# A change to a kernel

A Trainium2 kernel in Tile. Each change is traced through the code before it is run; then its result is given, and at the end why.

## The inputs

From the reference program:

~~~python
D_MODEL = 1024
BATCH = 1
SEQ = 512
DEPTH = 1
SG_WIDTH = 512
SG_GROUPS = 8
SG_GROUP_DIM = SG_WIDTH // SG_GROUPS
CHUNK = 128
CV_WIDTH = 512
CV_KERNEL = 31
SB_HEADS = 8
SB_HEAD_DIM = 64
SB_WIDTH = SB_HEADS * SB_HEAD_DIM
Q_BLOCK = 128
N_BRANCH = 3
D_FF = 2816
FFN_KERNEL = 3
IN_COLS = 2 * SG_WIDTH + 2 * CV_WIDTH + 3 * SB_WIDTH + N_BRANCH * D_MODEL
EPS = 1e-6
D_RNN = 1024
N_RNN_BLOCKS = 8
RNN_BLOCK = D_RNN // N_RNN_BLOCKS
CONV_WIDTH = 4
LRU_C = 8.0
HEAD_DIM = 64
N_Q_HEADS = 16
N_KV_HEADS = 4
Q_PER_KV = N_Q_HEADS // N_KV_HEADS
D_ATTN = N_Q_HEADS * HEAD_DIM
D_KV = N_KV_HEADS * HEAD_DIM
WINDOW = 128
BLOCK = 128
ROPE_DIM = HEAD_DIM // 4
ROPE_THETA = 500000.0
NORM_EPS = 1e-6
OFF_RNN_X = 0
OFF_RNN_G = OFF_RNN_X + D_RNN
OFF_Q = OFF_RNN_G + D_RNN
OFF_K = OFF_Q + D_ATTN
OFF_V = OFF_K + D_KV
OFF_ATTN_G = OFF_V + D_KV
OFF_MERGE_R = OFF_ATTN_G + D_ATTN
OFF_MERGE_A = OFF_MERGE_R + D_MODEL
D_IN = OFF_MERGE_A + D_MODEL
_drawn_inputs = setup_inputs
def setup_inputs(seed=0):
    out = dict(first_inputs(seed))
    for name, value in second_inputs(seed + 1).items():
        if name != "x":
            out[name + "_2"] = value
    return out
def setup_inputs(seed=0):
    import zlib
    import numpy as np
    out = dict(_drawn_inputs(seed))
    spreads = {}
    factors = {'sg_ln_g': 4.952,
     'sg_ln_b': 4.713,
     'cv_ln_g': 2.93,
     'cv_ln_b': 3.515,
     'q_norm_g': 7.554,
     'k_norm_g': 7.9,
     'norm_g_2': 8.0,
     'conv_b_2': 5.558,
     'lru_b_a_2': 42.343,
     'lru_b_x_2': 35.286,
     'attn_sinks_2': 38.72,
     'final_norm_g_2': 8.086}
    for name, (base, spread) in spreads.items():
        noise = np.random.default_rng([zlib.crc32(name.encode()), seed]).standard_normal(out[name].shape)
        drawn = base * np.exp(spread * noise) if base else spread * noise
        out[name] = __import__('jax').numpy.asarray(drawn.astype(out[name].dtype))
    for name, factor in factors.items():
        out[name] = (out[name] * factor).astype(out[name].dtype)
    return out
~~~

## The kernel

This version passes the check below.

~~~python
from contextlib import ExitStack
import concourse.bass as bass
import concourse.tile as tile
from concourse import mybir
from concourse._compat import with_exitstack
from concourse.masks import make_identity
F32 = mybir.dt.float32
F32R = mybir.dt.float32r
BF16 = mybir.dt.bfloat16
AF = mybir.ActivationFunctionType
ALU = mybir.AluOpType
P = 128
T = 512
D = 1024
KT = D // P
NT = T // P
NFF = 22
EPS = 1e-6
NEG = -1e30
CONV_LATE = 600
URGENT = 300
CH = 8
C_U, C_V, C_P, C_G = 0, 512, 1024, 1536
C_Q, C_K, C_VV, C_GATE = 2048, 2560, 3072, 3584
B_U, B_GR, B_Q, B_K, B_V, B_GA, B_MR, B_MA = 0, 1024, 2048, 3072, 3328, 3584, 4608, 5632
def _tile_cols(base, m):
    return list(range(base + m * P, base + (m + 1) * P))
def _head_perm(base, m):
    kvp, j = divmod(m, 4)
    h0, h1 = (2 * kvp) * 4 + j, (2 * kvp + 1) * 4 + j
    return [base + h0 * 64 + e for e in range(64)] + [base + h1 * 64 + e for e in range(64)]
def weight_plan():
    plan = []
    def rows(k):
        return list(range(k * P, (k + 1) * P))
    def add(name, ks, cols):
        for k in ks:
            plan.append((name, rows(k), cols))
    K8, K4 = range(8), range(4)
    for base in (C_V, C_VV):
        for k in K8:
            for m in range(4):
                add("w_in", [k], _tile_cols(base, m))
    for m in range(4):
        add("w_in", K8, _tile_cols(C_G, m))
        add("w_in", K8, _tile_cols(C_P, m))
    for base in (C_U, C_Q, C_K):
        for m in range(4):
            add("w_in", K8, _tile_cols(base, m))
    for br, nm in enumerate(("w_a_out", "w_b_out")):
        for m in range(8):
            add("w_in", K8, _tile_cols(C_GATE + br * D, m))
            add(nm, K4, _tile_cols(0, m))
        for m in range(8 if br == 0 else 0):
            add("w_in", K8, _tile_cols(C_GATE + 2 * D, m))
    for m in range(8):
        add("w_c_out", K4, _tile_cols(0, m))
    for m in range(8):
        add("w_out", K8, _tile_cols(0, m))
    for m in range(NFF):
        add("w_up", K8, _tile_cols(0, m))
        add("w_up", K8, _tile_cols(0, m + NFF))
    for m in range(8):
        add("w_down", range(NFF), _tile_cols(0, m))
    for k in K8:
        for m in range(2):
            add("w_in_2", [k], _tile_cols(B_V, m))
    for m in range(2):
        add("w_in_2", K8, _tile_cols(B_K, m))
    for base in (B_Q, B_GA):
        for m in range(8):
            add("w_in_2", K8, _head_perm(base, m))
    for m in range(9):
        if m < 8:
            add("w_in_2", K8, _tile_cols(B_U, m))
            add("w_in_2", K8, _tile_cols(B_GR, m))
        if m > 0:
            plan.append(("lru_w_a_2", m - 1, None))
            plan.append(("lru_w_x_2", m - 1, None))
    for m in range(8):
        add("w_in_2", K8, _tile_cols(B_MR, m))
        add("w_rnn_out_2", K8, _tile_cols(0, m))
    for m in range(8):
        add("w_in_2", K8, _tile_cols(B_MA, m))
        for k in K8:
            plan.append(("w_attn_out_2", _head_perm(0, k), _tile_cols(0, m)))
    for m in range(8):
        add("w_o_2", K8, _tile_cols(0, m))
    return plan
N_CHUNK = len(weight_plan()) // CH
_PRM = [
    ("ln1_g", 8), ("b_gate", 24), ("cv_w", 124), ("cv_b", 4), ("cv_ln_g", 4), ("cv_ln_b", 4),
    ("q_norm_g", 1), ("k_norm_g", 1), ("ln2_g", 8), ("ffn_conv_w", 132), ("ffn_conv_b", 44),
    ("norm_g_2", 8), ("conv_w_2", 32), ("conv_b_2", 8), ("lru_b_a_2", 8), ("lru_b_x_2", 8),
    ("lru_lambda_2", 8), ("final_norm_g_2", 8),
]
PO, _n = {}, 0
for _k, _c in _PRM:
    PO[_k] = _n
    _n += _c
N_PRM = _n
@with_exitstack
def tile_hybrid_two_block(ctx, tc, xT, wts, prm_d, row_d, sgw_d, rope_d, sink_d, out):
    nc = tc.nc
    V, A, G, PE = nc.vector, nc.scalar, nc.gpsimd, nc.tensor
    const = ctx.enter_context(tc.tile_pool(name="const", bufs=1))
    wp = ctx.enter_context(tc.tile_pool(name="wp", bufs=3))
    pm = ctx.enter_context(tc.tile_pool(name="pm", bufs=4, space=bass.MemoryType.PSUM))
    cnt = [0]
    def nm(s):
        cnt[0] += 1
        return f"{s}{cnt[0]}"
    def bank(tag="mm"):
        return pm.tile([P, 512], F32, tag=tag, name=nm(tag))
    raw, conv = {}, {}
    def w_load(c):
        if c < N_CHUNK and c not in raw:
            raw[c] = wp.tile([P, CH * P], F32, tag="raw", bufs=2, name=f"raw{c}")
            if c == 0:
                for q in (slice(0, 512), slice(512, 1024)):
                    nc.sync.dma_start(out=raw[c][:, q], in_=wts[c][:, q])
            else:
                nc.sync.dma_start(out=raw[c], in_=wts[c])
    def w_split(c):
        if c < N_CHUNK and c not in conv:
            w_load(c)
            if c < N_CHUNK - 5:
                h = wp.tile([P, CH * P], F32R, tag="wh", name=f"wh{c}")
                l = wp.tile([P, CH * P], F32R, tag="wl", name=f"wl{c}")
            else:
                g = grp()
                h, l = (g[:, q : q + 2].rearrange("p a b -> p (a b)") for q in (0, 2))
            step = 512 if c == 0 else CH * P
            for o in range(0, CH * P, step):
                if c == 0 and o == 0:
                    V.tensor_copy(out=h[:, o : o + step], in_=raw[c][:, o : o + step])
                else:
                    A.copy(out=h[:, o : o + step], in_=raw[c][:, o : o + step])
                V.tensor_tensor(
                    out=l[:, o : o + step], in0=raw[c][:, o : o + step],
                    in1=h[:, o : o + step].bitcast(F32), op=ALU.subtract,
                )
            conv[c] = (h, l)
    wpos = [0]
    def take(n, width=P):
        res = []
        for _ in range(n * P // width):
            c, o = divmod(wpos[0], CH)
            if o == 0 or not res:
                for cc in range(c, c + 3):
                    w_split(cc)
                for cc in range(c, c + 5):
                    w_load(cc)
            h, l = conv[c]
            res.append((h[:, o * P : o * P + width], l[:, o * P : o * P + width]))
            wpos[0] += width // P
        return res
    lanes, clk = {"a": [], "b": []}, {"t": 0, "credit": 0.0, "rate": 1.0, "a": 2, "b": 1}
    def add_bg(gen, lane="a"):
        task = [gen, 0, lane]
        lanes[lane].append(task)
        return task
    def step(task):
        cost, delay = next(task[0], (0, None))
        if delay is None:
            lanes[task[2]].remove(task)
        else:
            task[1] = clk["t"] + delay
        clk["credit"] -= cost
    def tick():
        clk["t"] += 1
        clk["credit"] = min(clk["credit"] + clk["rate"], 2 * clk["rate"] + 1)
        while clk["credit"] > 0:
            todo = [x for k in lanes for x in lanes[k][: clk[k]] if x[1] <= clk["t"]]
            if not todo:
                break
            step(todo[0])
    def finish(*tasks):
        for task in tasks:
            while task in lanes[task[2]]:
                step(task)
    spool = ctx.enter_context(tc.tile_pool(name="sums", bufs=1))
    dp = ctx.enter_context(tc.tile_pool(name="dram", bufs=1, space=bass.MemoryType.DRAM))
    spill = [dp.tile([P, T], F32, name=f"spill{m}") for m in range(KT)]
    prm = const.tile([P, N_PRM], F32, name="prm")
    n0 = PO["b_gate"]
    prm0 = const.tile([P, n0], F32, name="prm0")
    A.dma_start(out=prm0, in_=prm_d[:, 0:n0])
    S2 = spool.tile([P, T], F32, name="S2")
    warm = S2[:, 0 : T // 2].bitcast(BF16)
    V.memset(warm, 0.0)
    zero = const.tile([P, 1], F32, name="zero")
    V.memset(zero, 0.0)
    A.activation(S2[:, T - 1 : T], zero, AF.Identity)
    onesD = const.tile([P, P], F32, name="onesD")
    V.memset(onesD, 1.0 / D)
    onesDr = const.tile([P, P], F32R, name="onesDr")
    V.tensor_copy(out=onesDr, in_=onesD)
    ident = const.tile([P, P], F32, name="ident")
    make_identity(nc, ident)
    eps = const.tile([P, 8], F32, name="eps")
    for i in range(8):
        V.memset(eps[:, i : i + 1], (i + 1) * EPS)
    gp = ctx.enter_context(tc.tile_pool(name="gp", bufs=14))
    def grp(dt=F32R):
        return gp.tile([P, 4, T], dt, tag="g", name=nm("g"))
    class Area:
        def __init__(self, name, **bufs):
            self.es = ExitStack()
            self.pool = self.es.enter_context(tc.tile_pool(name=name, bufs=1, reuse_waits="tile"))
            self.bufs = bufs
        def tile(self, shape, dt=F32, tag="t"):
            return self.pool.tile(shape, dt, tag=tag, bufs=self.bufs[tag], name=nm(tag))
        def tmp(self, dt=F32):
            return self.tile([P, T], dt)
        def close(self):
            self.es.close()
    area = [None]
    def tmp(dt=F32):
        return area[0].tmp(dt)
    def urgent():
        return tc.high_priority(offset=URGENT)
    def pr(name, i=0):
        c = PO[name] + i
        return prm0[:, c : c + 1] if c < n0 else prm[:, c : c + 1]
    def split(src, h, l, eng="a"):
        if eng == "a":
            A.copy(out=h, in_=src)
        else:
            V.tensor_copy(out=h, in_=src)
        V.tensor_tensor(out=l, in0=src, in1=h.bitcast(F32), op=ALU.subtract)
    def mm3(ps, l, r, start, stop):
        (lh, ll), (rh, rl) = l, r
        PE.matmul(ps, lhsT=lh, rhs=rh, start=start, stop=False)
        PE.matmul(ps, lhsT=lh, rhs=rl, start=False, stop=False)
        PE.matmul(ps, lhsT=ll, rhs=rh, start=False, stop=stop)
    def project(acts, n=None, tag="mm"):
        n = n or len(acts)
        ps = bank(tag)
        w = take(n)
        for k in range(n):
            mm3(ps, w[k], acts[k], k == 0, k == n - 1)
            if k % 4 == 3:
                tick()
        return ps
    def split_eps(src, h, l, times=1):
        A.activation(h, src, AF.Identity, bias=eps[:, times - 1 : times])
        V.scalar_tensor_tensor(
            out=l, in0=src, scalar=times * EPS, in1=h.bitcast(F32), op0=ALU.add, op1=ALU.subtract
        )
    def rsqrt(y, v, scale=1.0, tag="t"):
        A.activation(y, v, AF.Abs_reciprocal_sqrt, scale=scale)
        t = area[0].tile([P, v.shape[-1]], F32, tag)[0 : v.shape[0]]
        V.scalar_tensor_tensor(out=t, in0=y, scalar=-0.5 * scale, in1=y, op0=ALU.mult, op1=ALU.mult)
        V.tensor_tensor(out=t, in0=t, in1=v, op=ALU.mult)
        V.scalar_tensor_tensor(out=y, in0=t, scalar=1.5, in1=y, op0=ALU.add, op1=ALU.mult)
    def mean_sq(S, tok=False, tag="aux", times=8):
        n = S.shape[-1]
        sh, sl = tmp(F32R)[:, 0:n], tmp(F32R)[:, 0:n]
        if times:
            split_eps(S, sh, sl, times)
        else:
            split(S, sh, sl)
        ps = bank(tag)[:, 0:n]
        PE.matmul(ps, lhsT=onesDr, rhs=sh, start=True, stop=False)
        PE.matmul(ps, lhsT=onesDr, rhs=sl, start=False, stop=True)
        if not tok:
            return ps, None
        pt = bank(tag)
        for i in range(NT):
            c = slice(i * P, (i + 1) * P)
            PE.matmul(pt[:, 2 * i : 2 * i + 2], lhsT=sh[:, c], rhs=onesDr[:, 0:2], start=True, stop=False)
            PE.matmul(pt[:, 2 * i : 2 * i + 2], lhsT=sl[:, c], rhs=onesDr[:, 0:2], start=False, stop=True)
        return ps, pt
    def rms_r(ps):
        y = tmp()[:, 0 : ps.shape[-1]]
        rsqrt(y, ps)
        return y
    def rms_tok(pt):
        y = area[0].tile([P, 2 * NT], F32, "s")
        rsqrt(y, pt[:, 0 : 2 * NT], tag="s")
        return y
    def columns(R, tag="aux"):
        ps = bank(tag)
        for i in range(NT):
            PE.transpose(ps[:, i * P : (i + 1) * P], R[:, i * P : (i + 1) * P], ident)
        y = area[0].tile([P, NT], F32, "s")
        V.tensor_copy(out=y, in_=ps[:, 0:T:P])
        return y
    def scaled_parts(x, g, h, l):
        first = A.activation(h, x, AF.Identity, scale=g)
        V.scalar_tensor_tensor(
            out=l, in0=x, scalar=g, in1=h.bitcast(F32), op0=ALU.mult, op1=ALU.subtract
        )
        return first
    def pieces(hs, ls):
        return [(hs[k // 4][:, k % 4], ls[k // 4][:, k % 4]) for k in range(4 * len(hs))]
    def split_all(srcs):
        res = pieces([grp() for _ in srcs], [grp() for _ in srcs])
        for k, (h, l) in enumerate(res):
            split(srcs[k // 4][:, k % 4], h, l)
        return res
    def accumulate_sq(S, x, first):
        if first:
            A.activation(S, x, AF.Square)
        else:
            sq = tmp()[:, 0 : x.shape[-1]]
            A.activation(sq, x, AF.Square)
            V.tensor_tensor(out=S, in0=S, in1=sq, op=ALU.add)
    area[0] = Area("b1", t=15, s=6, B=4, stat=1, sel=1, selb=1, zeros=1)
    ps = bank("aux")
    for _ in range(8):
        PE.matmul(ps, lhsT=warm[:, 0:P], rhs=warm, start=True, stop=True)
    xs = [grp(F32), grp(F32)]
    for k in range(KT):
        nc.sync.dma_start(out=xs[k // 4][:, k % 4], in_=xT[k])
        if k < 2:
            w_load(k)
    nc.sync.dma_start(out=prm[:, n0:], in_=prm_d[:, n0:])
    xs = [xs[k // 4][:, k % 4] for k in range(KT)]
    xgH, xgL = [grp(), grp()], [grp(), grp()]
    xg = pieces(xgH, xgL)
    S = tmp()
    hH, hL = [grp(), grp()], [grp(), grp()]
    hh = pieces(hH, hL)
    vv = grp(F32)
    rt = {}
    def normed():
        ps, pt = mean_sq(S, tok=True)
        rt["tok"] = rms_tok(pt)
        R0 = rms_r(ps)
        for j in range(KT):
            hf = tmp()
            V.scalar_tensor_tensor(
                out=hf, in0=xs[j], scalar=pr("ln1_g", j), in1=R0, op0=ALU.mult, op1=ALU.mult
            )
            split(hf, *hh[j])
    for k in range(2):
        first = scaled_parts(xs[k], pr("ln1_g", k), *xg[k])
        with tc.issue_after(first.ins):
            if k == 0:
                w_split(0)
            accumulate_sq(S, xs[k], k == 0)
    pvs = []
    for which in range(2):
        pv = [bank(("mm", "aux")[which]) for _ in range(NT)]
        pvs.append(pv)
        for k in range(KT):
            (w,) = take(4, 512)
            cols = [slice(t * P, (t + 1) * P) for t in range(NT)]
            if which == 0 and k == 0:
                for i, (a, b) in enumerate(((0, 0), (0, 1), (1, 0))):
                    for t in range(NT):
                        PE.matmul(pv[t], lhsT=xg[k][a][:, cols[t]], rhs=w[b], start=i == 0, stop=False)
            else:
                for t in range(NT):
                    mm3(pv[t], (xg[k][0][:, cols[t]], xg[k][1][:, cols[t]]), w, k == 0, k == KT - 1)
            if which == 0 and k + 2 < KT:
                scaled_parts(xs[k + 2], pr("ln1_g", k + 2), *xg[k + 2])
                accumulate_sq(S, xs[k + 2], False)
            if which == 0 and k == KT - 1:
                normed()
    sgw = grp(F32)[:, 0:2].rearrange("p a b -> p (a b)")
    nc.sync.dma_start(out=sgw, in_=sgw_d)
    row = grp(F32)[:, 0:3].rearrange("p a b -> p (a b)")
    nc.sync.dma_start(out=row, in_=row_d)
    st = area[0].tile([P, 4 * NT], F32, "stat")
    vs = grp(F32)
    for t in range(NT):
        A.activation(
            vs[:, t], pvs[0][t], AF.Gelu_apprx_tanh, scale=rt["tok"][:, 2 * t : 2 * t + 1],
            accum_out=st[:, t : t + 1],
        )
    for t in range(NT):
        r = rt["tok"][:, 2 * t : 2 * t + 1]
        A.activation(vv[:, t], pvs[1][t], AF.Identity, scale=r)
    def sg_norm():
        for g in range(8):
            c = slice(g * P, (g + 1) * P)
            G.affine_select(
                out=sgw[:, c], in_=sgw[:, c], compare_op=ALU.is_ge, fill=0.0, base=0,
                pattern=[[1, P]], channel_multiplier=-1,
            )
        V.tensor_scalar(out=st[:, 0:NT], in0=st[:, 0:NT], scalar1=1.0 / 512, scalar2=None, op0=ALU.mult)
        for t in range(NT):
            v = vs[:, t]
            V.tensor_scalar(out=v, in0=v, scalar1=st[:, t : t + 1], scalar2=None, op0=ALU.subtract)
            sq = tmp()
            A.activation(sq, v, AF.Square, accum_out=st[:, NT + t : NT + t + 1])
            yield 0.4, 0
        rs = st[:, 2 * NT : 3 * NT]
        V.tensor_scalar(
            out=st[:, NT : 2 * NT], in0=st[:, NT : 2 * NT], scalar1=1.0 / 512, scalar2=EPS, op0=ALU.mult, op1=ALU.add
        )
        rsqrt(rs, st[:, NT : 2 * NT], tag="s")
        yield 0.5, 0
        for t in range(NT):
            v = vs[:, t]
            V.scalar_tensor_tensor(
                out=v, in0=v, scalar=rs[:, t : t + 1], in1=row[:, 0:T], op0=ALU.mult, op1=ALU.mult
            )
            V.tensor_tensor(out=v, in0=v, in1=row[:, T : 2 * T], op=ALU.add)
            yield 1.3, 0
    norm_task = add_bg(sg_norm())
    cin, acc = grp(F32), grp(F32)
    def conv31(i):
        c, a = cin[:, i], acc[:, i]
        A.activation(a, c, AF.Identity, scale=pr("cv_w", 30 * 4 + i), bias=pr("cv_b", i))
        with tc.high_priority(offset=-CONV_LATE):
            for d in range(1, 31):
                V.scalar_tensor_tensor(
                    out=a[:, d:T], in0=c[:, 0 : T - d], scalar=pr("cv_w", (30 - d) * 4 + i), in1=a[:, d:T],
                    op0=ALU.mult, op1=ALU.add,
                )
    clk.update(rate=1.6)
    for i in range(4):
        ps = project(hh)
        sg = tmp()
        A.activation(sg, ps, AF.Sigmoid)
        ps = project(hh)
        V.tensor_tensor(out=cin[:, i], in0=sg, in1=ps, op=ALU.mult)
        conv31(i)
    us = grp(F32)
    for m in range(4):
        ps = project(hh)
        A.activation(us[:, m], ps, AF.Gelu_apprx_tanh)
    finish(norm_task)
    ya4 = grp(F32)
    def sg_mix():
        pss = [bank("aux") for _ in range(4)]
        for m in range(4):
            for c in range(NT):
                for e in range(2):
                    g = 2 * m + e
                    PE.matmul(
                        pss[m][e * 64 : e * 64 + 64, c * P : (c + 1) * P], lhsT=vs[:, c, g * 64 : g * 64 + 64],
                        rhs=sgw[:, g * P : (g + 1) * P], start=True, stop=True,
                    )
        for m in range(4):
            ya = ya4[:, m].rearrange("p (c t) -> p c t", c=NT)
            bs = row[:, 2 * T + m * P : 2 * T + (m + 1) * P].unsqueeze(1).to_broadcast([P, NT, P])
            V.tensor_tensor(out=ya, in0=pss[m].rearrange("p (c t) -> p c t", c=NT), in1=bs, op=ALU.add)
            V.tensor_tensor(out=ya4[:, m], in0=ya4[:, m], in1=us[:, m], op=ALU.mult)
            yield 1.3, 0
    mix_task = add_bg(sg_mix())
    selD = tmp()
    V.memset(selD, 0.0)
    for j in range(4):
        V.memset(selD[0:64, 10 * j : 10 * j + 1], 1.0 / 64)
        V.memset(selD[64:128, 10 * j + 1 : 10 * j + 2], 1.0 / 64)
    sel = area[0].tile([P, 32], F32R, "sel")
    V.tensor_copy(out=sel, in_=selD[:, 0:32])
    selB = area[0].tile([P, 4, P], F32R, "selb")
    zeros = area[0].tile([P, T], F32, "zeros")
    V.memset(zeros, 0.0)
    selBf = tmp()
    V.memset(selBf, 0.0)
    for base in (0, 32):
        blk = selBf[base : base + 8]
        V.memset(blk, 1.0)
        blk = blk.rearrange("p (a b) -> p a b", a=4)
        G.affine_select(
            out=blk, in_=blk, compare_op=ALU.is_ge, fill=0.0, base=0, pattern=[[P, 4], [1, P]],
            channel_multiplier=-64,
        )
        G.affine_select(
            out=blk, in_=blk, compare_op=ALU.is_ge, fill=0.0, base=63, pattern=[[-P, 4], [-1, P]],
            channel_multiplier=64,
        )
    V.tensor_copy(out=selB, in_=selBf.rearrange("p (a b) -> p a b", a=4))
    def qk_norm(f, gname, scale):
        parts = []
        for j in range(4):
            sq = tmp()
            A.activation(sq, f[:, j], AF.Square)
            sh, sl = tmp(F32R), tmp(F32R)
            split_eps(sq, sh, sl)
            parts.append((sh, sl))
            yield 1.02, 0
            if j % 2 == 1:
                yield 0, 2
                if j == 1:
                    pss = bank("aux")
                for i in (j - 1, j):
                    s8 = sel[:, 8 * i : 8 * i + 8]
                    PE.matmul(pss[0:8], lhsT=s8, rhs=parts[i][0], start=i == 0, stop=False)
                    PE.matmul(pss[0:8], lhsT=s8, rhs=parts[i][1], start=False, stop=i == 3)
        r2 = tmp(F32R)
        A.copy(out=r2, in_=zeros)
        with urgent():
            y = tmp()
            rsqrt(y[0:8], pss[0:8])
            if scale != 1.0:
                V.tensor_scalar(out=y[0:8], in0=y[0:8], scalar1=scale, scalar2=None, op0=ALU.mult)
            A.copy(out=r2[0:8], in_=y[0:8])
            V.tensor_tensor(out=r2[32:40], in0=y[0:8], in1=r2[0:8].bitcast(F32), op=ALU.subtract)
        yield 3.5, 5
        for j in range(4):
            ps = bank("aux")
            PE.matmul(ps, lhsT=selB[:, j], rhs=r2, start=True, stop=True)
            V.scalar_tensor_tensor(
                out=f[:, j], in0=f[:, j], scalar=pr(gname), in1=ps, op0=ALU.mult, op1=ALU.mult
            )
            yield 0.66, 0
    fq, fk = grp(F32), grp(F32)
    heads, ready = [], []
    def queue_heads():
        yield from qk_norm(fq, "q_norm_g", 0.125)
        while len(ready) < 2:
            yield 0, 1
        yield from qk_norm(fk, "k_norm_g", 1.0)
        heads.extend(add_bg(attention(m)) for m in range(4))
    for f in (fq, fk):
        for m in range(4):
            A.copy(out=f[:, m], in_=project(hh))
        ready.append(f)
        if f is fq:
            qk_task = add_bg(queue_heads())
    def high_low(f, r, o, g):
        A.copy(out=g[r], in_=f[r])
        V.tensor_tensor(out=g[o], in0=f[r], in1=g[r].bitcast(F32), op=ALU.subtract)
    def low_high(g, r, o, g2):
        A.copy(out=g2[o], in_=g[r].bitcast(F32))
        A.copy(out=g2[r], in_=g[o].bitcast(F32))
    yc = []
    offs = [0, 128, 384, 768]
    def attention(m):
        Bs = [area[0].tile([P, 1280], F32, "B") for _ in range(2)]
        for tiles in (((3,), (2, 0)), ((1,),)):
            z = {}
            for blocks in tiles:
                pss, c0 = [bank("aux") for _ in range(2)], 0
                for i in blocks:
                    cx = (i + 1) * P
                    for e in range(2):
                        r = slice(e * 64, e * 64 + 64)
                        z[i, e] = pss[e][:, c0 : c0 + cx]
                        PE.matmul(
                            z[i, e], lhsT=fq[r, m, i * P : cx], rhs=fk[r, m, 0:cx], start=True, stop=True
                        )
                    c0 += cx
            for i, e in z:
                cx = (i + 1) * P
                qs = slice(i * P, cx)
                F, R = tmp(), tmp()
                Bi = Bs[e][:, offs[i] : offs[i] + cx]
                A.activation(F[:, 0:cx], z[i, e], AF.Sigmoid, scale=-1.0)
                A.activation(Bi, z[i, e], AF.Sigmoid)
                for x, fill in ((F[:, qs], 1.0), (Bi[:, qs], 0.0)):
                    G.affine_select(
                        out=x, in_=x, compare_op=ALU.is_gt, fill=fill, base=0, pattern=[[-1, P]],
                        channel_multiplier=1,
                    )
                V.tensor_tensor_scan(
                    out=R[:, 0:cx][:, ::-1], data0=F[:, 0:cx][:, ::-1], data1=zero.to_broadcast([P, cx]),
                    initial=1.0, op0=ALU.mult, op1=ALU.add,
                )
                V.tensor_tensor(out=Bi[:, 0 : cx - 1], in0=Bi[:, 0 : cx - 1], in1=R[:, 1:cx], op=ALU.mult)
                yield 0.2 + 0.27 * (i + 1), 0
        yield 0, 1
        parts = {}
        for j in range(NT):
            n = (NT - j) * P
            for e in range(2):
                ps = bank("aux")
                for i in range(j, NT):
                    PE.transpose(
                        ps[:, (i - j) * P : (i - j + 1) * P],
                        Bs[e][:, offs[i] + j * P : offs[i] + (j + 1) * P], ident,
                    )
                parts[j, e] = tmp()[:, 0:n]
                if e == 0:
                    A.copy(out=parts[j, e], in_=ps[:, 0:n])
                else:
                    V.tensor_copy(out=parts[j, e], in_=ps[:, 0:n])
            yield 0.1 + 0.13 * (NT - j), 1
        po = bank("aux")
        for j in range(NT):
            for e in range(2):
                PE.matmul(
                    po[e * 64 : e * 64 + 64, j * P : T], lhsT=vv[:, j, m * P + e * 64 : m * P + e * 64 + 64],
                    rhs=parts[j, e], start=j == 0, stop=j == NT - 1,
                )
        if not yc:
            yc.append(grp(F32))
        A.copy(out=yc[0][:, m], in_=po)
        yield 0, 0
    def cv_norm():
        def mean2(tiles, times):
            s = tmp()
            V.tensor_tensor(out=s, in0=tiles[0], in1=tiles[1], op=ALU.add)
            V.tensor_tensor(out=s, in0=s, in1=tiles[2], op=ALU.add)
            V.tensor_tensor(out=s, in0=s, in1=tiles[3], op=ALU.add)
            return mean_sq(s, times=times)[0]
        ts = [acc[:, i] for i in range(4)]
        ps = mean2(ts, 0)
        yield 4.08, 0
        for i in range(4):
            V.scalar_tensor_tensor(out=ts[i], in0=ps, scalar=-2.0, in1=ts[i], op0=ALU.mult, op1=ALU.add)
        sqs = []
        for i in range(4):
            sqs.append(tmp())
            A.activation(sqs[i], ts[i], AF.Square)
        yield 2.4, 0
        ps = mean2(sqs, 4)
        r = tmp()
        rsqrt(r, ps, 2.0)
        yield 8.16, 0
        for i in range(4):
            V.tensor_tensor(out=ts[i], in0=ts[i], in1=r, op=ALU.mult)
            sg = tmp()
            A.activation(sg, ts[i], AF.Sigmoid, scale=pr("cv_ln_g", i), bias=pr("cv_ln_b", i))
            V.tensor_scalar(
                out=ts[i], in0=ts[i], scalar1=pr("cv_ln_g", i), scalar2=pr("cv_ln_b", i),
                op0=ALU.mult, op1=ALU.add,
            )
            V.tensor_tensor(out=ts[i], in0=ts[i], in1=sg, op=ALU.mult)
            yield 1.6, 0
    finish(mix_task)
    mg = [grp(F32), grp(F32)]
    mg = [mg[m // 4][:, m % 4] for m in range(KT)]
    clk.update(rate=1.7)
    def gate(m, br, sg):
        A.activation(sg, project(hh), AF.Sigmoid, bias=pr("b_gate", br * 8 + m))
        return sg
    for br, y in enumerate((ya4, acc)):
        if br == 1:
            finish(cv_task)
        ys = split_all([y])
        for m in range(KT):
            sg = gate(m, br, tmp())
            ps = project(ys)
            if br == 0:
                V.tensor_tensor(out=mg[m], in0=sg, in1=ps, op=ALU.mult)
            else:
                V.tensor_tensor(out=sg, in0=sg, in1=ps, op=ALU.mult)
                V.tensor_tensor(out=mg[m], in0=mg[m], in1=sg, op=ALU.add)
        if br == 0:
            cv_task = add_bg(cv_norm(), "b")
            sgs = [grp(F32), grp(F32)]
            sgs = [gate(m, 2, sgs[m // 4][:, m % 4]) for m in range(KT)]
    finish(qk_task)
    finish(*heads)
    ys = split_all(yc)
    mgs = pieces([grp(), grp()], [grp(), grp()])
    for m in range(KT):
        ps = project(ys)
        V.tensor_tensor(out=sgs[m], in0=sgs[m], in1=ps, op=ALU.mult)
        V.tensor_tensor(out=mg[m], in0=mg[m], in1=sgs[m], op=ALU.add)
        split(mg[m], *mgs[m])
    area[0].close()
    area[0] = Area("ffn", t=12, s=6, g=3)
    def residual(ps, res, x, g, parts, S, m, scale=None):
        V.tensor_tensor(out=x, in0=ps, in1=res, op=ALU.add)
        scaled_parts(x, g, *parts)
        accumulate_sq(S, x, m == 0)
    X = [grp(F32), grp(F32)]
    X = [X[m // 4][:, m % 4] for m in range(KT)]
    xg = pieces([grp(), grp()], [grp(), grp()])
    S = tmp()
    xres = []
    for m in range(KT):
        x = tmp()
        nc.sync.dma_start(out=x, in_=xT[m])
        ps = project(mgs)
        residual(ps, x, X[m], pr("ln2_g", m), xg[m], S, m)
    with urgent():
        R1 = rms_r(mean_sq(S)[0])
    h2 = pieces([grp(), grp()], [grp(), grp()])
    def norm2():
        for k in range(KT):
            hf = tmp()
            V.scalar_tensor_tensor(
                out=hf, in0=X[k], scalar=pr("ln2_g", k), in1=R1, op0=ALU.mult, op1=ALU.mult
            )
            split(hf, *h2[k])
            yield 1.3, 0
    norm_task = add_bg(norm2())
    clk.update(rate=0.7)
    EARLY = 4
    ffs = []
    def up_conv(m, early):
        y, a = project(xg if early else h2), tmp()
        if early:
            ps, y = y, tmp()
            V.tensor_tensor(out=y, in0=ps, in1=R1, op=ALU.mult)
        A.activation(a, y, AF.Identity, scale=pr("ffn_conv_w", 88 + m), bias=pr("ffn_conv_b", m))
        for d in (1, 2):
            V.scalar_tensor_tensor(
                out=a[:, d:T], in0=y[:, 0 : T - d], scalar=pr("ffn_conv_w", (2 - d) * 44 + m), in1=a[:, d:T],
                op0=ALU.mult, op1=ALU.add,
            )
        return a
    cur = []
    for m in range(NFF):
        if m == EARLY:
            finish(norm_task)
        a = up_conv(m, m < EARLY)
        A.activation(a, a, AF.Silu)
        b = up_conv(m + NFF, m < EARLY)
        V.tensor_tensor(out=a, in0=a, in1=b, op=ALU.mult)
        if not cur:
            ng = len(ffs) // 2
            cur = [area[0].tile([P, 4, T], F32R, "g") if ng < 3 else grp()]
            cur = [cur[0][:, q] for q in range(4)]
        h, l = cur.pop(0), cur.pop(0)
        split(a, h, l)
        ffs.append((h, l))
    xg3 = pieces([grp(), grp()], [grp(), grp()])
    S = S2
    for m in range(KT):
        ps = project(ffs)
        residual(ps, X[m], X[m], pr("norm_g_2", m), xg3[m], S, m)
        nc.sync.dma_start(out=spill[m], in_=X[m])
    area[0].close()
    area[0] = Area("b2", t=12, s=24, v=1, vd=1, p=4, u=6, rope=2, mask=1, sink=1, s8=3)
    VV = area[0].tile([P, NT, 256], F32, "v")
    pv = [bank("aux") for _ in range(NT)]
    for k in range(KT):
        (w,) = take(2, 256)
        for t in range(NT):
            c = slice(t * P, (t + 1) * P)
            mm3(pv[t][:, 0:256], (xg3[k][0][:, c], xg3[k][1][:, c]), w, k == 0, k == KT - 1)
    cos, sin = area[0].tile([P, T], F32, "rope"), area[0].tile([P, T], F32, "rope")
    nc.sync.dma_start(out=cos, in_=rope_d[0])
    nc.sync.dma_start(out=sin, in_=rope_d[1])
    sink = area[0].tile([P, 16], F32, "sink")
    nc.sync.dma_start(out=sink, in_=sink_d)
    mask = area[0].tile([P, 3, P], F32, "mask")
    V.memset(mask, 0.0)
    for i, (w, fill) in enumerate(((-1, 8 * NEG), (-1, 1.0), (1, 1.0))):
        G.affine_select(
            out=mask[:, i], in_=mask[:, i], compare_op=ALU.is_ge, fill=fill, base=0, pattern=[[w, P]],
            channel_multiplier=-w,
        )
    with urgent():
        R2 = rms_r(mean_sq(S, tag="mm")[0])
        V.tensor_tensor(out=cos, in0=cos, in1=R2, op=ALU.mult)
        V.tensor_tensor(out=sin, in0=sin, in1=R2, op=ALU.mult)
    lam = prm[:, PO["lru_lambda_2"] : PO["lru_lambda_2"] + 8]
    sp4, hb = area[0].tile([P, 8], F32, "s8"), area[0].tile([P, 16], F32, "s8")
    def softplus():
        def s8():
            return area[0].tile([P, 8], F32, "s")
        ab, e, z, w, q = s8(), s8(), s8(), s8(), s8()
        V.tensor_scalar(out=ab, in0=lam, scalar1=-1.0, scalar2=None, op0=ALU.mult)
        V.tensor_tensor(out=ab, in0=ab, in1=lam, op=ALU.min)
        A.activation(e, ab, AF.Exp)
        V.tensor_scalar(out=z, in0=e, scalar1=2.0, scalar2=None, op0=ALU.add)
        V.reciprocal(out=z, in_=z)
        V.tensor_tensor(out=z, in0=z, in1=e, op=ALU.mult)
        V.tensor_tensor(out=w, in0=z, in1=z, op=ALU.mult)
        V.tensor_scalar(out=q, in0=w, scalar1=1.0 / 19, scalar2=1.0 / 17, op0=ALU.mult, op1=ALU.add)
        for d in (15, 13, 11, 9, 7, 5, 3, 1):
            V.tensor_tensor(out=q, in0=q, in1=w, op=ALU.mult)
            V.tensor_scalar(out=q, in0=q, scalar1=1.0 / d, scalar2=None, op0=ALU.add)
        V.tensor_tensor(out=q, in0=q, in1=z, op=ALU.mult)
        V.tensor_scalar(out=q, in0=q, scalar1=8.0, scalar2=None, op0=ALU.mult)
        V.tensor_scalar(out=sp4, in0=lam, scalar1=-4.0, scalar2=0.0, op0=ALU.mult, op1=ALU.max)
        V.tensor_tensor(out=sp4, in0=sp4, in1=q, op=ALU.add)
        V.tensor_scalar(
            out=hb, in0=prm[:, PO["lru_b_a_2"] : PO["lru_b_a_2"] + 16], scalar1=0.5, scalar2=None, op0=ALU.mult
        )
    softplus()
    h3 = pieces([grp(), grp()], [grp(), grp()])
    def norm3():
        for k in range(KT):
            hf = tmp()
            V.scalar_tensor_tensor(
                out=hf, in0=X[k], scalar=pr("norm_g_2", k), in1=R2, op0=ALU.mult, op1=ALU.mult
            )
            split(hf, *h3[k])
            yield 1.3, 0
    norm_task = add_bg(norm3())
    clk.update(rate=0.70)
    def rope(ps):
        f, sh = tmp(), tmp()
        V.stream_shuffle(sh, ps, [i + 8 if i < 8 else i - 8 if i < 16 else i for i in range(32)])
        V.tensor_tensor(out=f, in0=ps, in1=cos, op=ALU.mult)
        V.tensor_tensor(out=sh, in0=sh, in1=sin, op=ALU.mult)
        V.tensor_tensor(out=f, in0=f, in1=sh, op=ALU.add)
        return f
    lo, hi = slice(0, 64), slice(64, 128)
    KS = [grp(), grp()]
    for kvp in range(2):
        f = rope(project(xg3))
        if kvp == 0:
            rtok = columns(R2, "mm")
        for e, (r, o) in enumerate(((lo, hi), (hi, lo))):
            high_low(f, r, o, KS[kvp][:, 2 * e])
            low_high(KS[kvp][:, 2 * e], r, o, KS[kvp][:, 2 * e + 1])
    for t in range(NT):
        A.activation(VV[:, t], pv[t][:, 0:256], AF.Identity, scale=rtok[:, t : t + 1])
    VD = area[0].tile([P, NT - 1, 256], F32, "vd")
    V.tensor_tensor(out=VD, in0=VV[:, 0 : NT - 1], in1=VV[:, 1:NT], op=ALU.subtract)
    ya = []
    def window_attention(kvp, n):
        nk = P if n == 0 else 2 * P
        qs = slice(n * P, (n + 1) * P)
        ks = slice((n + 1) * P - nk, (n + 1) * P)
        prs = []
        for e in range(2):
            kv = 2 * kvp + e
            S4 = area[0].tile([P, 4, P], F32, "p")
            prs.append(S4)
            m4, nm4, es, sm = (area[0].tile([P, 4], F32, "s") for _ in range(4))
            per = T // nk
            for j0 in range(0, 4, per):
                ps = bank("aux")
                for d in range(per):
                    z, q = ps[:, d * nk : (d + 1) * nk], QS[kv][:, j0 + d, qs]
                    PE.matmul(z, lhsT=q, rhs=KS[kvp][:, 2 * e, ks], start=True, stop=False)
                    PE.matmul(z, lhsT=q, rhs=KS[kvp][:, 2 * e + 1, ks], start=False, stop=True)
                z = ps.rearrange("p (d k) -> p d k", d=per)
                x = S4[:, j0 : j0 + per]
                if n == 0:
                    V.tensor_tensor(out=x, in0=z, in1=mask[:, 0:1].to_broadcast([P, 4, P]), op=ALU.add)
                else:
                    A.copy(out=x, in_=z[:, :, P:nk])
                    V.copy_predicated(x, mask[:, 1:2].bitcast(mybir.dt.int32).to_broadcast([P, 2, P]), z[:, :, 0:P])
                yield 0.5, 0
            V.tensor_reduce(out=m4, in_=S4, axis=mybir.AxisListType.X, op=ALU.max)
            sk = sink[:, kv * 4 : kv * 4 + 4]
            V.scalar_tensor_tensor(out=m4, in0=m4, scalar=0.125, in1=sk, op0=ALU.mult, op1=ALU.max)
            V.tensor_scalar(out=nm4, in0=m4, scalar1=-1.0, scalar2=None, op0=ALU.mult)
            V.tensor_tensor(out=es, in0=sk, in1=m4, op=ALU.subtract)
            A.activation(es, es, AF.Exp)
            for j in range(4):
                A.activation(
                    S4[:, j], S4[:, j], AF.Exp, scale=0.125, bias=nm4[:, j : j + 1], accum_out=sm[:, j : j + 1]
                )
            yield 0.95, 1
            V.tensor_tensor(out=sm, in0=sm, in1=es, op=ALU.add)
            V.reciprocal(out=sm, in_=sm)
            V.tensor_tensor(out=S4, in0=S4, in1=sm.unsqueeze(2).to_broadcast([P, 4, P]), op=ALU.mult)
            yield 0.9, e
        own, prev = [tmp(), tmp()], []
        for e in range(2):
            ps = bank("aux")
            for j in range(4):
                PE.transpose(ps[:, j * P : (j + 1) * P], prs[e][:, j], ident)
            A.copy(out=own[e], in_=ps)
            if n > 0:
                prev.append(tmp())
                V.tensor_tensor(
                    out=prev[e].rearrange("p (a b) -> p a b", a=4), in0=ps.rearrange("p (a b) -> p a b", a=4),
                    in1=mask[:, 2:3].to_broadcast([P, 4, P]), op=ALU.mult,
                )
        yield 1.4 if n else 0.1, 2
        po = bank("aux")
        sums = [(VV[:, n], own)] + ([(VD[:, n - 1], prev)] if n else [])
        for i, (v, w) in enumerate(sums):
            for e in range(2):
                f = kvp * P + e * 64
                PE.matmul(
                    po[e * 64 : e * 64 + 64], lhsT=v[:, f : f + 64], rhs=w[e], start=i == 0, stop=i == len(sums) - 1
                )
        y = ya[kvp][:, :, qs]
        V.scalar_tensor_tensor(
            out=y, in0=po.rearrange("p (a b) -> p a b", a=4), scalar=0.5, in1=y, op0=ALU.mult, op1=ALU.mult
        )
        yield 0.66, 5
    def silu2(ps, out):
        t = tmp()
        A.activation(t, ps, AF.Tanh, scale=0.5)
        V.scalar_tensor_tensor(out=out, in0=t, scalar=1.0, in1=ps, op0=ALU.add, op1=ALU.mult)
    QS = [grp() for _ in range(4)]
    for kvp in range(2):
        for j in range(4):
            f = rope(project(xg3))
            high_low(f, lo, hi, QS[2 * kvp][:, j])
            high_low(f, hi, lo, QS[2 * kvp + 1][:, j])
    finish(norm_task)
    clk.update(rate=1.05)
    units = []
    for kvp in range(2):
        ya.append(grp(F32))
        for j in range(4):
            silu2(project(h3), ya[kvp][:, j])
        units += [add_bg(window_attention(kvp, n)) for n in range(NT)]
    yr = [grp(F32), grp(F32)]
    def lru(m, u, uh, ul):
        ps, pi = project([(uh, ul)]), project([(uh, ul)])
        t, i, v = tmp(), tmp(), tmp()
        A.activation(t, ps, AF.Tanh, scale=0.5, bias=hb[:, m : m + 1])
        A.activation(i, pi, AF.Tanh, scale=0.5, bias=hb[:, 8 + m : 9 + m])
        V.tensor_scalar(out=t, in0=t, scalar1=1.0, scalar2=sp4[:, m : m + 1], op0=ALU.add, op1=ALU.mult)
        a = tmp()
        A.activation(a, t, AF.Exp, scale=-1.0)
        A.activation(t, t, AF.Tanh)
        V.tensor_tensor(out=v, in0=a, in1=a, op=ALU.mult)
        V.scalar_tensor_tensor(out=v, in0=v, scalar=1.0, in1=t, op0=ALU.add, op1=ALU.mult)
        V.scalar_tensor_tensor(out=i, in0=i, scalar=1.0, in1=u, op0=ALU.add, op1=ALU.mult)
        return m, a, v, i
    def recurrence(pair):
        for m, a, v, i in pair:
            A.activation(v, v, AF.Sqrt, scale=1.0 / 16)
        for m, a, v, i in pair:
            V.tensor_tensor(out=v, in0=v, in1=i, op=ALU.mult)
            V.tensor_tensor_scan(out=a, data0=a, data1=v, initial=0.0, op0=ALU.mult, op1=ALU.add)
            y = yr[m // 4][:, m % 4]
            V.tensor_tensor(out=y, in0=y, in1=a, op=ALU.mult)
    late, pair = None, []
    clk.update(rate=0.40)
    for m in range(9):
        if m < 8:
            ps = project(h3)
            with urgent():
                u = area[0].tile([P, T], F32, "u")
                A.activation(u, ps, AF.Identity, scale=pr("conv_w_2", 24 + m), bias=pr("conv_b_2", m))
                for d in (1, 2, 3):
                    V.scalar_tensor_tensor(
                        out=u[:, d:T], in0=ps[:, 0 : T - d], scalar=pr("conv_w_2", (3 - d) * 8 + m), in1=u[:, d:T],
                        op0=ALU.mult, op1=ALU.add,
                    )
                uh, ul = area[0].tile([P, T], F32R, "u"), area[0].tile([P, T], F32R, "u")
                split(u, uh, ul)
            silu2(project(h3), yr[m // 4][:, m % 4])
        if late:
            pair.append(lru(*late))
            if len(pair) == 2:
                recurrence(pair)
                pair = []
        late = (m, u, uh, ul)
    clk.update(rate=1.65)
    mg = [grp(F32), grp(F32)]
    mg = [mg[m // 4][:, m % 4] for m in range(KT)]
    for br in range(2):
        if br == 1:
            finish(*units)
        ys = split_all(yr if br == 0 else ya)
        if br == 1:
            mgs = pieces([grp(), grp()], [grp(), grp()])
        for m in range(KT):
            t = tmp()
            A.activation(t, project(h3), AF.Tanh, scale=0.5)
            ps = project(ys)
            if br == 0:
                V.scalar_tensor_tensor(out=mg[m], in0=t, scalar=1.0, in1=ps, op0=ALU.add, op1=ALU.mult)
            else:
                V.scalar_tensor_tensor(out=t, in0=t, scalar=1.0, in1=ps, op0=ALU.add, op1=ALU.mult)
                V.tensor_tensor(out=mg[m], in0=mg[m], in1=t, op=ALU.add)
                split(mg[m], *mgs[m])
    X = [grp(F32), grp(F32)]
    for m in range(KT):
        nc.sync.dma_start(out=X[m // 4][:, m % 4], in_=spill[m])
    ws = [take(KT) for _ in range(KT)]
    S, whole = tmp(), 5
    steps = [(m, slice(0, T)) for m in range(whole)]
    steps += [(m, c) for c in (slice(0, T // 2), slice(T // 2, T)) for m in range(whole, KT)]
    for m, c in steps:
        ps = bank()[:, c]
        for k in range(KT):
            mm3(ps, ws[m][k], (mgs[k][0][:, c], mgs[k][1][:, c]), k == 0, k == KT - 1)
        x = X[m // 4][:, m % 4, c]
        V.scalar_tensor_tensor(out=x, in0=ps, scalar=0.5, in1=x, op0=ALU.mult, op1=ALU.add)
        if m < KT - 1:
            accumulate_sq(S[:, c], x, m == 0)
        else:
            sq = tmp()[:, c]
            A.activation(sq, x, AF.Square)
        V.tensor_scalar(out=x, in0=x, scalar1=pr("final_norm_g_2", m), scalar2=None, op0=ALU.mult)
        if m == KT - 2:
            sh, sl = tmp(F32R)[:, c], tmp(F32R)[:, c]
            split_eps(S[:, c], sh, sl, 8)
        if m < KT - 1:
            continue
        ps = bank("aux")[:, c]
        PE.matmul(ps, lhsT=onesDr, rhs=sh, start=True, stop=False)
        PE.matmul(ps, lhsT=onesDr, rhs=sl, start=False, stop=False)
        PE.matmul(ps, lhsT=onesD, rhs=sq, start=False, stop=True)
        with urgent():
            R3 = rms_r(ps)
        for m in range(0, KT, 2):
            y = area[0].tile([P, 2, T // 2], F32)
            x = X[m // 4][:, m % 4 : m % 4 + 2, c]
            V.tensor_tensor(out=y, in0=x, in1=R3.unsqueeze(1).to_broadcast([P, 2, T // 2]), op=ALU.mult)
            (nc.sync if m % 4 else A).dma_start(out=out[m : m + 2, :, c].rearrange("a p t -> p a t"), in_=y)
    area[0].close()
    assert wpos[0] == CH * N_CHUNK
def _pack(inp):
    import numpy as np
    f32 = np.float32
    a = {k: np.asarray(v) for k, v in inp.items()}
    w = np.empty((N_CHUNK, P, CH, P), f32)
    for i, (name, r, c) in enumerate(weight_plan()):
        src = a[name][0]
        w[i // CH, :, i % CH] = src[r] if c is None else src[r[0] : r[-1] + 1, c[0] : c[-1] + 1] if (
            r[-1] - r[0] == P - 1 and c[-1] - c[0] == P - 1
        ) else src[np.ix_(r, c)]
    cols = []
    for name, n in _PRM:
        v = a[name].reshape(-1)
        v = np.concatenate([v, v]) if v.size == 64 else v
        cols.append(v.reshape(n, P).T)
    def wide(v):
        return np.broadcast_to(v.reshape(1, -1), (P, v.size))
    sgb = np.repeat(a["sg_b"][0].reshape(4, 2, P), 64, axis=1).transpose(1, 0, 2).reshape(P, 4 * P)
    row = np.concatenate([wide(a["sg_ln_g"]), wide(a["sg_ln_b"]), sgb], axis=1)
    pos = np.arange(T, dtype=f32)
    inv = f32(500000.0) ** (-np.arange(0, 16, 2, dtype=f32) / f32(16))
    ang = (pos[:, None] * inv[None, :]).astype(f32)
    co, si = np.cos(ang).T.astype(f32), np.sin(ang).T.astype(f32)
    cos, sin = np.ones((P, T), f32), np.zeros((P, T), f32)
    for b in (0, 64):
        cos[b : b + 8] = cos[b + 8 : b + 16] = co
        sin[b : b + 8] = -si
        sin[b + 8 : b + 16] = si
    arrays = dict(
        xT=a["x"][0].T.reshape(KT, P, T), wts=w.reshape(N_CHUNK, P, CH * P), prm=np.concatenate(cols, axis=1),
        row=row, sgw=a["sg_w"][0].transpose(2, 0, 1).reshape(P, 8 * P), rope=np.stack([cos, sin]),
        sink=wide(a["attn_sinks_2"]),
    )
    return {k: np.ascontiguousarray(v, dtype=f32) for k, v in arrays.items()}
def kernel(**inputs):
    import concourse.bacc as bacc
    import numpy as np
    from concourse.bass_utils import run_bass_kernel_spmd
    arrays = {f"in_{k}": v for k, v in _pack(inputs).items()}
    nc = bacc.Bacc("TRN2", target_bir_lowering=False, num_devices=1)
    args = {
        k[3:]: nc.dram_tensor(k, v.shape, mybir.dt.from_np(v.dtype), kind="ExternalInput").ap()
        for k, v in arrays.items()
    }
    out = nc.dram_tensor("out", (KT, P, T), F32, kind="ExternalOutput").ap()
    with tile.TileContext(nc) as tc:
        tile_hybrid_two_block(
            tc, args["xT"], args["wts"], args["prm"], args["row"], args["sgw"], args["rope"], args["sink"], out
        )
    r = run_bass_kernel_spmd(nc, [arrays], core_ids=[0])
    got = r.results[0]["out"]
    return np.ascontiguousarray(got.reshape(D, T).T).reshape(1, T, D)
~~~

## The check

Each version is built for the chip and then run in the instruction-level simulator with its race detector on. The run must end, and the outputs must be finite and agree with the reference within bounds. A version can fail by a data race, a semaphore race, a deadlock, NaN or inf, wrong values, a read of memory that it has not written, or a refusal by the build. The simulator fills memory that was never written with NaN and refuses most reads of bytes that still belong to an earlier tile. Tile gives a tile its slot at its first write; tiles of one tag take their slots in the order in which the code first writes them, while other ready work may be reordered; a deadlock over slots is found when the kernel is built. The race detector takes semaphore waits and drains, with what follows from them, as order. Queue order serves between TensorE's matmuls and transposes, except in the row-tile case below; on another engine it does not order a compute instruction's write after an earlier compute instruction's read, whatever the distance. It also counts as data races, when nothing orders them, two engines on one PSUM bank and 32-partition quadrant, reads included; two matmuls from different row tiles of one tiling mode into one bank and quadrant; and two Pool instructions in which different Q7 cores both read or both write the same 16 partitions, the cores being counted from each operand's start partition. A wait on an engine's compute instruction covers its earlier compute instructions. Most reads of SBUF or PSUM bytes last written under another tensor's name are refused, padding included.

## Change 1, to the kernel above

~~~diff
--- before.py
+++ after.py
@@ -524,28 +524,37 @@
         A.copy(out=g2[r], in_=g[o].bitcast(F32))
     yc = []
     offs = [0, 128, 384, 768]
+    shared = {}
+    def scores(banks, m, i, c0):
+        cx = (i + 1) * P
+        z = [ps[:, c0 : c0 + cx] for ps in banks]
+        for e in range(2):
+            r = slice(e * 64, e * 64 + 64)
+            PE.matmul(z[e], lhsT=fq[r, m, i * P : cx], rhs=fk[r, m, 0:cx], start=True, stop=True)
+        return z
     def attention(m):
         Bs = [area[0].tile([P, 1280], F32, "B") for _ in range(2)]
-        for tiles in (((3,), (2, 0)), ((1,),)):
+        for blocks in ((3, 2, 0), (1,)):
             z = {}
-            for blocks in tiles:
-                pss, c0 = [bank("aux") for _ in range(2)], 0
-                for i in blocks:
-                    cx = (i + 1) * P
-                    for e in range(2):
-                        r = slice(e * 64, e * 64 + 64)
-                        z[i, e] = pss[e][:, c0 : c0 + cx]
-                        PE.matmul(
-                            z[i, e], lhsT=fq[r, m, i * P : cx], rhs=fk[r, m, 0:cx], start=True, stop=True
-                        )
-                    c0 += cx
-            for i, e in z:
+            if blocks[0] == 3:
+                one, two = ([bank("aux") for _ in range(2)] for _ in range(2))
+                z[3] = scores(one, m, 3, 0)
+                z[2] = scores(two, m, 2, 0)
+                z[0] = scores(two, m, 0, 384)
+            elif m % 2 == 0:
+                both = [bank("aux") for _ in range(2)]
+                z[1], shared[m + 1] = scores(both, m, 1, 0), scores(both, m + 1, 1, 256)
+            else:
+                while m not in shared:
+                    yield 0, 1
+                z[1] = shared.pop(m)
+            for i, e in ((i, e) for i in z for e in range(2)):
                 cx = (i + 1) * P
                 qs = slice(i * P, cx)
                 F, R = tmp(), tmp()
                 Bi = Bs[e][:, offs[i] : offs[i] + cx]
-                A.activation(F[:, 0:cx], z[i, e], AF.Sigmoid, scale=-1.0)
-                A.activation(Bi, z[i, e], AF.Sigmoid)
+                A.activation(F[:, 0:cx], z[i][e], AF.Sigmoid, scale=-1.0)
+                A.activation(Bi, z[i][e], AF.Sigmoid)
                 for x, fill in ((F[:, qs], 1.0), (Bi[:, qs], 0.0)):
                     G.affine_select(
                         out=x, in_=x, compare_op=ALU.is_gt, fill=fill, base=0, pattern=[[-1, P]],
~~~

### Trace

**Step 1. Hunk by hunk.**
- `shared = {}` is a Python dict carrying PSUM views from one generator to another.
- `scores(banks, m, i, c0)` emits two matmuls for block row `i` of head pair `m`, into columns `c0 : c0+(i+1)*128` of two given banks, with e=0 on partitions 0-63 of `fq`/`fk` and e=1 on 64-127.
- `one, two` are four tag "aux" banks, now requested together. z[3] goes to `one`; z[2] and z[0] go to `two` at columns 0 and 384.
- For even m, `both` is two "aux" banks holding z[1] of m at 0 and of m+1 at 256. Odd m pops `shared`.
- The reader loop uses `z[i][e]` with i outer and e inner.

**Step 2. Shapes and indices.** z[3] is 512 columns wide, z[2] is 0:384, z[0] is 384:512, z[1] is 0:256 and the shared one 256:512. Each fits a 2 KiB bank of 512 fp32. The reader order is (3,0),(3,1),(2,0),(2,1),(0,0),(0,1), then (1,0),(1,1). This gives the same set of blocks, each with its own columns and the same `offs`.

**Step 3. Are the operands of m+1 ready when m emits its matmuls?** `heads.extend(...)` runs only after both `qk_norm` generators have ended, and these rewrite all four `fq[:, j]` and `fk[:, j]`. The early read therefore follows its writers in the code, and Tile tracks the dependency.

**Step 4. Flags and row tiles in a shared bank.** `both[0]` receives only e=0 matmuls and `both[1]` only e=1, so no bank sees two row tiles. Each matmul is complete in itself with `start=True`, on disjoint columns. As the Trainium skill states for PSUM, `first_mm` clears bits and not data, so the second write leaves z[1] of m intact. Sigmoid reads against the later matmul in one bank are serialized by Tile. No race here.

**Step 5. Can the `while m not in shared` loop spin for ever?** Head 0 precedes head 1 in lane a, and `todo[0]` prefers it. Head 0 has no delay before it fills `shared[1]`. In `finish`, head 0 ends first. The loop closes.

**Step 6. How long are the `both` slots held?** Pool `pm` has `bufs=4`, so "aux" has four slots. The last reader of `both` is the head 1 pair (1,0),(1,1), which comes after head 1's own six readers of the first group. Until then two of the four slots are occupied. Question: can everything between be served by the two that remain?

The code order needs the clock. Heads begin during the gate projections, with `rate=1.7` and lane a allowing two tasks. From the queueing of q/k there are dozens of ticks before `finish(*heads)`: 8 for fk, 24 for branch 0, 16 for the extra gates and 24 for branch 1. The q/k norms cost about 20 credits in all plus some delays, so heads 0 and 1 do run from `tick()`.

- Head 0 runs group (3,2,0) and then (1,), always with delay 0, so head 1 does not enter.
- Then `yield 0, 1` sets head 0 to tick t+1 at cost 0. Credit is still positive, so the loop picks head 1, whose ready time is 0.
- Head 1's first step emits the matmuls into `one` and `two`, then the reads for (3,0), and yields 1.28.
- Credit is capped at 2*1.7+1 = 4.4. Head 1's first group costs 2*1.28 + 2*1.01 + 2*0.47 = 5.52. Even from the cap, 4.4−1.28−1.28−1.01−1.01 is below zero, so the (0,e) reads are not emitted in this tick.
- At the next tick with credit, head 0 is `todo[0]` and emits its j=0 transposes: `ps = bank("aux")`, then `parts[j, e] = tmp()[:, 0:n]` written from `ps` by `A.copy` for e=0 and by `V.tensor_copy` for e=1.
- Only afterwards does head 1 emit its remaining F = `tmp()` writes.

**Step 7. Slots by hand in that order.** The "aux" first-write order is both0, both1, one0, one1, two0, two1, then head 0's ps(0,0). The tag "t" first-write order is F/R of head 1's emitted readers, then parts(0,0), then parts(0,1), then F of head 1's next reader.

Take the smallest case, where only (3,0) was emitted. both0/1 hold two slots and one0/one1 the other two. The (3,0) sigmoids free one0, and two0 takes it. two1 needs one1, whose readers are the (3,1) sigmoids; the first of them writes F(3,1). F(3,1) must be first written after parts(0,0) in tag "t". parts(0,0) is copied from ps(0,0), which must be first written after two1. The ring is two1 → F(3,1) → parts(0,0) → ps(0,0) → two1.

**Step 8. Do the larger cases escape?** With (3,0) and (3,1) emitted, both `one` banks free and two0/two1 take them. ps(0,0) then needs two0, two1 or `both` released. two0 needs the (0,0) reader and two1 the (0,1) reader; both write F tiles placed after parts(0,0). `both` needs readers later still. The same holds with (2,0) and (2,1) emitted. Every credit value ends in the ring.

**Step 9. Does the spare count of tag "t" help?** There are 15 slots, but the block is on order of first write, not on space. Reordering other ready work does not let F pass parts(0,0) within its tag.

**Step 10. Does the version before the change meet the same ring?** There `both` did not outlive head 0, so all four slots came free for head 1's `one` and `two`. After (3,0), one0's bank was free for ps(0,0), and its reads had been emitted already. The long hold of `both` is what removes that free bank.

**Step 11. Weighing.** Shapes, data readiness, bank rules and the spin loop close. The hold of two "aux" slots across the interleaving of heads 0 and 1 produces a slot cycle between tags "aux" and "t" on every credit value traced. The forecast is that scheduling cannot place the next bank, and the build reports a deadlock before any simulation.

Verdict before the run: it deadlocks (chance of passing: 6 in 100).

### Result

The version deadlocked.

~~~text
DeadlockException: Deadlock detected!
Tile aux188_1933 (needed by I-1934, InstMatmult from kernel.py::576) is waiting for a slot of tag 'aux' of pool 'pm' (bufs=4); all of that tag's slots are held by aux170_1842, aux171_1843, aux182_1893, aux183_1894.
Tile wh41_2150 (needed by I-2152, InstTensorCopy from kernel.py::138) is waiting for a slot of tag 'wh' of pool 'wp' (bufs=3); all of that tag's slots are held by wh38_1871, wh39_1996, wh40_2086.
Tile mm233_2149 (needed by I-2156, InstMatmult from kernel.py::234) is waiting for a slot of tag 'mm' of pool 'pm' (bufs=4); all of that tag's slots are held by mm177_1870, mm194_1958, mm202_1995, mm219_2085.
Tile raw43_2154 (needed by I-2155, InstDMACopy from kernel.py::123) is waiting for a slot of tag 'raw' of pool 'wp' (bufs=2); all of that tag's slots are held by raw41_2000, raw42_2090.
If the tiles on a line above must be live at the same time, raise bufs= for their tag or give some of them another tag.
  line 1035, in kernel: with tile.TileContext(nc) as tc:
~~~

## Trying a fix

Step 8's case with (3,0) and (3,1) emitted: aux170/aux171 are `both`, aux182/aux183 are `two`, and aux188 is head 0's first transpose bank. The repair must release `both` before an odd head requests `one` and `two`, so odd heads take block row 1 first.

~~~diff
--- before.py
+++ after.py
@@ -535,5 +535,5 @@
     def attention(m):
         Bs = [area[0].tile([P, 1280], F32, "B") for _ in range(2)]
-        for blocks in ((3, 2, 0), (1,)):
+        for blocks in ((3, 2, 0), (1,)) if m % 2 == 0 else ((1,), (3, 2, 0)):
             z = {}
             if blocks[0] == 3:
~~~

Head 1 now emits both readers of `both` before writing `one` or `two`. After (3,0), head 0's transposes can take one0's bank, as before the change. While head 2's pair waits for head 3, the other two slots serve short-lived transpose and output banks. Total costs stay equal, but emission order shifts; a tight fit among the 15 "t" slots or with `cv_norm` is the remaining risk, and it looks small. Chance of passing: 85 in 100.

The patched version passed the check.

The run confirms that the patched kernel builds and that its outputs agree with the reference; it was not run on a chip. The patch cures the fault and keeps the shared banks, giving up only that odd heads take (3, 2, 0) first. The try's "must release" is too strong: holding the odd head back until the even head has ended would likely serve too, though no run tested that.

## Why change 1 failed

The deciding rule comes from the check's text: tiles of one tag are first written in the order in which the code writes them. A free "t" slot therefore cannot let a waiting head's F tile pass `parts`. Before the change, each head read its own (1,) banks before its pause at `yield 0, 1`, so no bank stayed held for another head's later readers.

On a chip. The build stops while the instructions are being ordered, so no program exists and nothing reaches a chip.

The trace in hindsight. The forecast of a deadlock was right. Steps 6 to 8 decided it. The names in the message show how far head 1 got: between aux183 and aux188 lie four numbers, those of F and R for (3,0) and (3,1), so two readers had been emitted, within the limit of four that follows from step 6.

Step 10 names the real protection, and the patched version restores it in another form: the odd head reads the shared banks before it draws its own.

The failing build settles the slot doubt. It could not test steps 3 and 4, on data readiness and races; the passing run of the patched version, which keeps `scores` and the shared banks, reported no fault there. Step 5's loop did end: scheduling starts only when the `TileContext` is left, so the whole kernel body had been traced by then.

To carry over. When a Tile change lets one interleaved generator fill PSUM banks that another reads later, check whether the banks left over can serve everything emitted between, counting first-write order in the readers' scratch tag as a dependency too.
